# A change to a kernel

A Trainium2 kernel in raw Bass. Each change is traced through the code before it is run; then its result is given, and at the end why.

## The inputs

From the reference program:

~~~python
D_MODEL = 1024
BATCH = 1
SEQ = 256
DEPTH = 2
CTX_LEN = 256
GRID_W = 64
N_DIR = 2
N_BRANCH = 3
BRANCH_WIDTH = 512
RMS_EPS = 1e-6
NEG_INF = -1e30
RWKV_HEAD = 64
RWKV_HEADS = BRANCH_WIDTH // RWKV_HEAD
RWKV_DECAY_LORA = 64
RWKV_A_LORA = 64
RWKV_V_LORA = 32
RWKV_G_LORA = 128
RWKV_LNX_EPS = 64e-5
NA_HEAD = 64
NA_HEADS = BRANCH_WIDTH // NA_HEAD
NA_WIN_R = 8
NA_WIN_C = 16
NA_QC = 16
NA_BAND = NA_QC + NA_WIN_C
NA_NCB = GRID_W // NA_QC
MLSTM_HEADS = 4
MLSTM_DQK = 64
MLSTM_DV = BRANCH_WIDTH // MLSTM_HEADS
MLSTM_CHUNK = 64
GATE_CAP = 15.0
ROPE_ROT = MLSTM_DQK // 4
ROPE_BASE = 10000.0
N_EXPERTS = 64
TOP_K = 8
N_GROUPS = 8
TOPK_GROUPS = 4
D_EXPERT = 128
D_SHARED = 256
ROUTED_SCALE = 2.5
RWKV_COLS = 3 * BRANCH_WIDTH + N_DIR * RWKV_DECAY_LORA + N_DIR * RWKV_A_LORA + RWKV_G_LORA
NA_COLS = 3 * BRANCH_WIDTH
MLSTM_QK = MLSTM_HEADS * MLSTM_DQK
MLSTM_COLS = 2 * MLSTM_QK + 2 * BRANCH_WIDTH + 2 * N_DIR * MLSTM_HEADS
GATE_COLS = N_BRANCH * D_MODEL
~~~

The reference program's inputs, by name, type and shape:

~~~text
x: float32 [1, 256, 1024]
c: float32 [1, 1024]
ctx: float32 [1, 256, 1024]
c_ctx: float32 [1024]
w_ada: float32 [2, 1024, 6144]
b_ada: float32 [2, 6144]
norm1_g: float32 [2, 1024]
norm2_g: float32 [2, 1024]
w_in: float32 [2, 1024, 8080]
rw_mu: float32 [2, 1920]
rw_w0: float32 [2, 2, 512]
rw_w2: float32 [2, 2, 64, 512]
rw_a0: float32 [2, 2, 512]
rw_a2: float32 [2, 2, 64, 512]
rw_k_k: float32 [2, 512]
rw_k_a: float32 [2, 512]
rw_r_k: float32 [2, 8, 64]
rw_g2: float32 [2, 128, 512]
rw_lnx_g: float32 [2, 512]
rw_lnx_b: float32 [2, 512]
rw_v0: float32 [1, 512]
rw_v1: float32 [1, 512, 32]
rw_v2: float32 [1, 32, 512]
na_qn_g: float32 [2, 64]
na_kn_g: float32 [2, 64]
na_rpb: float32 [2, 8, 15, 31]
ml_i_bias: float32 [2, 2, 4]
ml_f_bias: float32 [2, 2, 4]
ml_norm_g: float32 [2, 512]
w_branch: float32 [2, 3, 512, 1024]
w_out: float32 [2, 1024, 1024]
moe_router: float32 [2, 1024, 64]
moe_bias: float32 [2, 64]
moe_w_gate: float32 [2, 64, 1024, 128]
moe_w_up: float32 [2, 64, 1024, 128]
moe_w_down: float32 [2, 64, 128, 1024]
sh_w_gate: float32 [2, 1024, 256]
sh_w_up: float32 [2, 1024, 256]
sh_w_down: float32 [2, 256, 1024]
~~~

## The kernel

This version passes the check below. Parts that the changes do not touch are left out, as marked.

~~~python
from contextlib import ExitStack
import numpy as np
import concourse.bass as bass
from concourse import mybir
F32 = mybir.dt.float32
U32 = mybir.dt.uint32
ALU = mybir.AluOpType
ACT = mybir.ActivationFunctionType
AX = mybir.AxisListType
P = 128
D = 1024
KD = D // P
SEQ = 256
CTX = 256
T = CTX + SEQ
# ... lines 16 to 18 left out
GRID_W = 64
HD = 64
HEADS = C // HD
# ... lines 22 to 32 left out
SLOTS = 128
# ... lines 34 to 36 left out
RING = 8
# ... lines 38 to 49 left out
    at = 0
# ... lines 51 to 59 left out
    at = 0
# ... lines 61 to 69 left out
def constants():
    c = np.zeros((P, NCST), np.float32)
    def put(name, a):
        at, n = CST[name]
# ... lines 74 to 106 left out
    row = np.arange(P)[:, None]
# ... lines 108 to 117 left out
class Signal:
    def __init__(self, sem, base=0):
        self.sem = sem
        self.base = base
    def at(self, n):
        return self.base + n
    def advance(self, n):
        self.base += n
class Kit:
    def __init__(self, nc):
        self.nc, self.free, self.used, self.count = nc, [], [], 0
    def signals(self, *names, fresh=False):
        out = []
        for n in names:
            self.count += 1
            if fresh or not self.free:
                s = Signal(self.nc.alloc_semaphore(f"{n}_{self.count}"))
            else:
                s = self.free.pop(0)
            if not fresh:
                self.used.append(s)
            out.append(s)
        return out
    def end_stage(self):
        self.free += self.used
        self.used = []
    def cst(self, name, rows=P):
        at, n = CST[name]
        return self.cst_sb[0:rows, at:at + n]
    def par(self, l, name, rows=P):
        at, n = PAR[name]
        return self.par_sb[0:rows, l * NPAR + at:l * NPAR + at + n]
ADA_FIRST = 4
ADA_BLOCKS = [(l, b) for l in range(DEPTH) for b in range(12)][ADA_FIRST:]
def finish_modulation(dve, k, l, b, s, psT, turned_view):
    dve.tensor_tensor(k.mod[:, l, s, b * 4:(b + 1) * 4], turned_view, k.par(l, "bada")[:, b * 4:(b + 1) * 4], ALU.add)
def scale_modulation(dve, k, l, b):
    at, g = {2: (1, "n1"), 3: (1, "n1"), 8: (4, "n2"), 9: (4, "n2")}[b]
    for s in range(2):
        last = dve.scalar_tensor_tensor(
# ... lines 158 to 223 stand in the diff
        tmp = ctx.enter_context(nc.sbuf_tensor(f"norm_tmp{l}{which}", [P, KD, T], F32))
# ... lines 225 to 244 stand in the diff
                act.activation(rstd[:, t0:T], ps[:, 0:N], ACT.Sqrt, scale=1.0 / D, bias=k.cst("eps")[:, 0:1]
                               ).then_inc(root_done.sem, 1)
                for c in range(KD):
                    act.wait_ge(scaled.sem, scaled.at(c + 1))
                    for s in range(2):
                        if s * CTX >= t0:
                            last = act.activation(h[:, c, s * CTX:(s + 1) * CTX], tmp[:, c, s * CTX:(s + 1) * CTX],
                                                  ACT.Identity,
                                                  scale=k.mod[:, l, s, scale * KD + c:scale * KD + c + 1],
                                                  bias=k.mod[:, l, s, shift * KD + c:shift * KD + c + 1])
                    last.then_inc(h_done.sem, 1)
            @block.vector
            def _(dve):
                dve.wait_ge(root_done.sem, root_done.at(1))
                dve.reciprocal(rstd[:, t0:T], rstd[:, t0:T])
                dve.drain()
                for c in range(KD):
                    dve.tensor_tensor(tmp[:, c, t0:T], x[:, c, t0:T], rstd[:, t0:T], ALU.mult).then_inc(scaled.sem, 1)
            @block.tensor
            def _(pe):
                for c in range(KD):
                    pe.wait_ge(sq_done.sem, sq_done.at(c + 1))
                    last = pe.matmul(ps[:, 0:N], k.cst("ones"), tmp[:, c, t0:T], start=c == 0, stop=c == KD - 1)
# ... lines 268 to 275 stand in the diff
    NBLK, NB = 10, 6
    ada = ADA_BLOCKS if l == 0 else []
    NA = len(ada)
# ... lines 279 to 290 stand in the diff
        if NA:
            aring = ctx.enter_context(nc.sbuf_tensor("ada_ring2", [P, 3, KD, 512], F32))
            row = ctx.enter_context(nc.sbuf_tensor("mod_row2", [P, 2, P], F32))
# ... lines 294 to 317 stand in the diff
                sp.wait_ge(h_saved.sem, h_saved.at(16))
            @block.tensor
            def _(pe):
                def modulate(a):
                    if a == 0:
                        pe.wait_ge(zeroed.sem, zeroed.at(1))
                    pe.wait_ge(ada_in[a % 3].sem, ada_in[a % 3].at(a // 3 * 16 + 16))
                    if a:
                        pe.wait_ge(ada_out.sem, ada_out.at(a))
                    for c in range(KD):
                        for g in range(4):
                            last = pe.matmul(psA[32 * g:32 * g + 2, 0:P], k.silu[:, c],
                                             aring[:, a % 3, c, g * P:(g + 1) * P], start=c == 0, stop=c == KD - 1)
                    last.then_inc(ada_done.sem, 1)
                def turn(a):
                    pe.wait_ge(ada_out.sem, ada_out.at(a + 1))
                    if a:
                        pe.wait_ge(ada_mod.sem, ada_mod.at(a))
                    pe.transpose(psT[:, 0:P], row[:, a % 2], k.cst("ident")).then_inc(ada_turned.sem, 1)
                for j in range(NBLK):
                    pe.wait_ge(win_in[j % 2].sem, win_in[j % 2].at(j // 2 * 16 + 16))
                    for m in range(4):
                        n = 4 * j + m
                        if n >= NB:
                            pe.wait_ge(tile_out.sem, tile_out.at(n - NB + 1))
                        for c in range(KD):
                            if j < 8:
                                last = pe.matmul(ps[:, n % NB, first(n):T], ring[:, j % 2, c, m * P:(m + 1) * P],
                                                 h[:, c, first(n):T], start=c == 0, stop=c == KD - 1)
                            else:
                                last = pe.matmul(ps[:, n % NB], h[:, c, m * P:(m + 1) * P], ring[:, j % 2, c],
                                                 start=c == 0, stop=c == KD - 1)
                        last.then_inc(tile_done.sem, 1)
                        if NA and m % 2:
                            a = 2 * j + m // 2
                            if a:
                                turn(a - 1)
                            modulate(a)
                if NA:
                    turn(NA - 1)
            @block.scalar
            def _(act):
                def row_out(a):
                    act.wait_ge(ada_done.sem, ada_done.at(a + 1))
                    if a >= 2:
                        act.wait_ge(ada_turned.sem, ada_turned.at(a - 1))
                    act.activation(row[:, a % 2], psA[:, 0:P], ACT.Copy).then_inc(ada_out.sem, 1)
                for n in range(4 * NBLK):
                    act.wait_ge(tile_done.sem, tile_done.at(n + 1))
                    if n < 36:
                        dst = (pr if n < 16 else pn if n < 32 else vna)[:, n % (16 if n < 32 else 4), first(n):T]
                        act.activation(dst, ps[:, n % NB, first(n):T], ACT.Copy).then_inc(tile_out.sem, 1)
                    else:
                        act.activation(vml[:, n % 4, :, 0:P], ps[:, n % NB].rearrange("p (h v) -> p h v", h=ML_HEADS),
                                       ACT.Copy).then_inc(tile_out.sem, 1)
                    if NA and n % 2:
                        row_out(n // 2)
            @block.vector
            def _(dve):
                if l == DEPTH - 1:
                    for n in (*range(R_T, R_T + KC), GD_T):
                        dve.memset(pr[:, n, 0:CTX], 0.0)
                if NA:
                    dve.memset(psA[:], 0.0).then_inc(zeroed.sem, 1)
                for a, (ml, b) in enumerate(ada):
                    dve.wait_ge(ada_turned.sem, ada_turned.at(a + 1))
                    for s in range(2):
                        finish_modulation(dve, k, ml, b, s, psT, psT[:, s:P:32])
                    dve.drain()
# ... lines 387 to 393 stand in the diff
            s.advance(16 * len(range(j, NA, 3)))
def stage_attention(nc, k, l, pn, vna):
    qt0 = 0 if l == 0 else 2
    NP = HEADS // 2
    units = [(hp, qt) for hp in range(NP) for qt in range(qt0, 4)]
    NU = len(units)
    (bias_in, sq_done, qsq_done, ksum_ps, qsum_ps, logged, rk_done, rq_done, normed, s_ps, s_out, max_done, exp_done, t_done,
     pt_out, o_ps, o_scaled, o_turned, o_out) = k.signals(
        "na_bias_in", "na_ksq", "na_qsq", "na_ksum", "na_qsum", "na_log", "na_rk", "na_rq", "na_normed", "na_scores",
        "na_scores_out", "na_max", "na_exp", "na_turned", "na_turned_out", "na_pv", "na_pv_scaled", "na_pv_turned",
        "na_pv_out")
    def nk(v):
        return CTX if units[v][1] < 2 else T
    with ExitStack() as ctx:
        def sb(name, shape):
            return ctx.enter_context(nc.sbuf_tensor(f"na_{name}{l}", shape, F32))
        bias = sb("bias", [P, HEADS, 2, SEQ])
        ksq = sb("ksq", [P, NP, T])
        qsq = sb("qsq", [P, NP, T])
        rk = sb("rk", [P, NP, T])
# ... lines 414 to 421 left out
        psS = ctx.enter_context(nc.psum_tensor(f"na_psS{l}", [P, 4, 512], F32))
        psT = ctx.enter_context(nc.psum_tensor(f"na_psT{l}", [P, 2, 4, P], F32))
        psO = ctx.enter_context(nc.psum_tensor(f"na_psO{l}", [P, 2, 512], F32))
        psQ = psO[:, 0, 0:4 * HEADS].rearrange("p (q h) -> p q h", q=4)
        mixed = psO[:, :, 0:P].rearrange("p b (h n) -> p b h n", h=2)
        with nc.Block(no_gpsimd_drain=True) as block:
            @block.sync
            def _(sp):
                sp.dma_start(bias[:], k.d_nab[l].rearrange("p (h q n) -> p h q n", h=HEADS, q=2)
                             ).then_inc(bias_in.sem, 16)
            @block.scalar
            def _(act):
                for i in range(NP):
                    act.activation(ksq[:, i], pn[:, NK_T + i], ACT.Square).then_inc(sq_done.sem, 1)
# ... lines 436 to 442 left out
                for i in range(NP):
                    act.wait_ge(logged.sem, logged.at(i + 1))
                    act.activation(rk[:, i], rk[:, i], ACT.Exp, scale=-0.5).then_inc(rk_done.sem, 1)
                act.wait_ge(logged.sem, logged.at(NP + 1))
                act.activation(rq[:, qt0:4], rq[:, qt0:4], ACT.Exp, scale=-0.5).then_inc(rq_done.sem, 1)
                def weigh(v):
                    act.wait_ge(max_done.sem, max_done.at(v + 1))
                    for e in range(2):
                        last = act.activation(s[:, v % 3, e, 0:nk(v)], s[:, v % 3, e, 0:nk(v)], ACT.Exp,
                                              bias=neg[:, v, e:e + 1], accum_out=tot[:, v, e:e + 1])
                    last.then_inc(exp_done.sem, 1)
                def turned_out(v):
                    for e in range(2):
# ... lines 456 to 459 left out
                        act.activation(pt[:, e, 0:n], psT[:, e, 0:n], ACT.Copy).then_inc(pt_out.sem, 1)
# ... lines 461 to 474 left out
            def _(dve):
# ... lines 476 to 488 left out
                def scores_out(v):
# ... lines 490 to 493 left out
                    for e in range(2):
                        bank, scale = 2 * (v % 2) + e, rq[:, qt, 2 * hp + e:2 * hp + e + 1]
# ... lines 496 to 504 left out
                def scaled(v):
# ... lines 506 to 519 left out
            def _(pe):
                for i in range(NP):
                    pe.wait_ge(sq_done.sem, sq_done.at(i + 1))
                    pe.matmul(psS[:, i], k.cst("blk"), ksq[:, i], start=True, stop=True).then_inc(ksum_ps.sem, 1)
# ... lines 524 to 539 left out
                def turn(v):
                    pe.wait_ge(exp_done.sem, exp_done.at(v + 1))
                    for e in range(2):
                        if v:
                            pe.wait_ge(pt_out.sem, pt_out.at(2 * v - 1 + e))
                        for j in range(nk(v) // P):
                            last = pe.transpose(psT[:, e, j], s[:, v % 3, e, j * P:(j + 1) * P], k.cst("ident"))
                        last.then_inc(t_done.sem, 1)
                def mix(v):
# ... lines 549 to 578 left out
def stage_mlstm(nc, k, l, pr, pn, vml):
# ... lines 580 to 587 left out
    NG = 3 if l == 0 else 2
    c0 = q0 * P
    with ExitStack() as ctx:
        def sb(name, shape):
            return ctx.enter_context(nc.sbuf_tensor(f"ml_{name}{l}", shape, F32))
        def pp(name, shape):
            return ctx.enter_context(nc.psum_tensor(f"ml_{name}{l}", shape, F32))
# ... lines 595 to 617 left out
        psT = pp("psT", [P, 2, 512])
# ... lines 619 to 628 left out
        with nc.Block(no_gpsimd_drain=True) as block:
            @block.sync
            def _(sp):
                sp.dma_start(mc[:], k.d_mlc).then_inc(cst_in.sem, 16)
            @block.gpsimd
            def _(pool):
                for d in range(2):
                    pool.memset(w[:, d], 0.0)
                pool.memset(vml[:, :, :, P:MV], 1.0).then_inc(zeroed.sem, 1)
            @block.scalar
            def _(act):
# ... lines 640 to 655 left out
                act.wait_ge(zeroed.sem, zeroed.at(1))
# ... lines 657 to 661 left out
                for u, (h, d) in enumerate(units):
                    row = d * 4 + h
                    def diagonal(i):
                        act.wait_ge(arg_done.sem, arg_done.at(u + 1))
                        n, cols = w_at(i, i)
                        return act.activation(w[:, d, n, cols], arg[:, d, i * P:(i + 1) * P], ACT.Exp,
                                              bias=gT[:, i, row:row + 1])
                    def full(i, j):
                        n, cols = w_at(i, j)
                        return act.activation(w[:, d, n, cols], bs[:, d, j * P:(j + 1) * P], ACT.Exp,
                                              bias=gT[:, i, row:row + 1])
# ... lines 673 to 675 left out
                    act.activation(bs[:, d, c0:T], psB[:, c0:T], ACT.Copy).then_inc(bs_done.sem, 1)
# ... lines 677 to 695 left out
            def _(dve):
# ... lines 697 to 720 left out
                dve.tensor_scalar(gc[:], g[:, 0:CTX], F[:, CTX - 1:CTX], None, ALU.add).then_inc(b_done.sem, 1)
                dve.wait_ge(cst_in.sem, cst_in.at(16))
# ... lines 723 to 782 left out
            def _(pe):
# ... lines 784 to 794 left out
                pe.wait_ge(cst_in.sem, cst_in.at(16))
# ... lines 796 to 813 left out
                def mix(u):
# ... lines 815 to 844 left out
def stage_rwkv_features(nc, k, l, pr, sg, aa, kk, ka, g):
# ... lines 846 to 854 left out
    with ExitStack() as ctx:
        def sb(name, shape):
            return ctx.enter_context(nc.sbuf_tensor(f"rf_{name}{l}", shape, F32))
# ... lines 858 to 868 left out
        ps = ctx.enter_context(nc.psum_tensor(f"rf_ps{l}", [P, 4, 512], F32))
# ... lines 870 to 873 left out
        with nc.Block(no_gpsimd_drain=True) as block:
            @block.sync
            def _(sp):
                sp.dma_start(lw[:], k.d_lora[l]).then_inc(w_in.sem, 16)
                if l:
                    sp.dma_start(vf[:], k.d_vf).then_inc(vf_moved.sem, 16)
                else:
                    sp.wait_ge(shifted.sem, shifted.at(NT))
                    sp.dma_start(k.d_vf, pr[:, V_T:V_T + KC]).then_inc(vf_moved.sem, 16)
                    sp.wait_ge(vf_moved.sem, vf_moved.at(16))
            @block.scalar
            def _(act):
# ... lines 886 to 892 left out
                for n, (kind, d, c) in enumerate(jobs):
                    act.wait_ge(lora_done.sem, lora_done.at(n + 1))
                    if kind == "w":
                        last = act.activation(sg[:, d, c], ps[:, n % 4], ACT.Sigmoid,
                                              bias=k.par(l, "w0")[:, d * KC + c:d * KC + c + 1])
                    elif kind == "a":
                        last = act.activation(aa[:, d, c], ps[:, n % 4], ACT.Sigmoid,
                                              bias=k.par(l, "a0")[:, d * KC + c:d * KC + c + 1])
# ... lines 901 to 993 left out
def stage_rwkv_scan(nc, k, l, pr, pn, sg, aa, kk, ka, y):
# ... lines 995 to 998 left out
    sem = [dict(zip(names, k.signals(*[f"scan{d}_{n}" for n in names]))) for d in range(2)]
# ... lines 1000 to 1003 left out
    with ExitStack() as ctx:
        def sb(name, shape):
            return [ctx.enter_context(nc.sbuf_tensor(f"sc_{name}{l}{d}", shape, F32)) for d in range(2)]
# ... lines 1007 to 1019 left out
        at = sb("at", [P, KC, L])
        cm = [pr[:, WD_T:WD_T + 3].rearrange("p a (b c n) -> p (a b) c n", b=2, c=KC),
              ctx.enter_context(nc.sbuf_tensor(f"sc_cm{l}", [P, 6, KC, L], F32))[:]]
# ... lines 1023 to 1028 left out
        S = sb("S", [P, KC, L])
        wl = [sb(f"wl{b}", [P, KC]) for b in range(2)]
        ps = [ctx.enter_context(nc.psum_tensor(f"sc_ps{l}{d}", [P, 4, 512], F32)) for d in range(2)]
# ... lines 1032 to 1042 left out
        psS = [half(d, 2, 1) for d in range(2)]
# ... lines 1044 to 1117 left out
            def _(pool):
                for n in range(1, NST):
                    for d in range(2):
                        operands(pool, d, n)
# ... lines 1122 to 1256 left out
                                last.then_inc(sem[d]["turned"].sem, 1)
# ... lines 1258 to 1305 left out
def stage_rwkv_readout(nc, k, l, pr, aa, ka, g, y):
    (y_sum, mean_ps, cen, sq_done, var_ps, logged, root_done, both_a, bon_in, bon_ps, bon_out, scaled, affine, out_done) = \
        k.signals("ro_ysum", "ro_mean", "ro_centred", "ro_sq", "ro_var", "ro_log", "ro_root", "ro_both_a", "ro_bonus_in",
                  "ro_bonus", "ro_bonus_out", "ro_scaled", "ro_affine", "ro_out")
    t0 = 0 if l == 0 else CTX
    N = T - t0
    with ExitStack() as ctx:
        def sb(name, n):
            return ctx.enter_context(nc.sbuf_tensor(f"ro_{name}{l}", [P, n, N], F32))
# ... lines 1315 to 1318 left out
        with nc.Block(no_gpsimd_drain=True) as block:
            @block.gpsimd
            def _(pool):
                for c in range(KC):
                    pool.tensor_tensor(t1[:, c], aa[:, 0, c, t0:T], aa[:, 1, c, t0:T], ALU.add).then_inc(both_a.sem, 1)
# ... lines 1324 to 1353 left out
            def _(act):
                for c in range(KC):
                    act.wait_ge(cen.sem, cen.at(c + 1))
                    act.activation(sq[:, c], y[:, 0, c, t0:T], ACT.Square).then_inc(sq_done.sem, 1)
                for c in range(KC):
                    act.wait_ge(var_ps.sem, var_ps.at(c + 1))
                    act.activation(root[:, c], psV[:, c, 0:N], ACT.Ln, scale=1.0 / HD, bias=k.cst("eps")[:, 1:2]
                                   ).then_inc(logged.sem, 1)
                for c in range(KC):
                    act.wait_ge(logged.sem, logged.at(c + 1))
                    act.activation(root[:, c], root[:, c], ACT.Exp, scale=-0.5).then_inc(root_done.sem, 1)
                for c in range(KC):
                    act.wait_ge(scaled.sem, scaled.at(c + 1))
                    act.activation(y[:, 0, c, t0:T], y[:, 0, c, t0:T], ACT.Identity, scale=k.par(l, "lg")[:, c:c + 1],
                                   bias=k.par(l, "lb")[:, c:c + 1]).then_inc(affine.sem, 1)
            @block.tensor
            def _(pe):
                for c in range(KC):
                    pe.wait_ge(y_sum.sem, y_sum.at(c + 1))
                    if c >= 2:
                        pe.wait_ge(cen.sem, cen.at(c - 1))
                    pe.matmul(psM[:, c % 2, 0:N], k.cst("blk"), y[:, 0, c, t0:T], start=True, stop=True
                              ).then_inc(mean_ps.sem, 1)
                for c in range(KC):
                    pe.wait_ge(sq_done.sem, sq_done.at(c + 1))
                    pe.matmul(psV[:, c, 0:N], k.cst("blk"), sq[:, c], start=True, stop=True).then_inc(var_ps.sem, 1)
                for c in range(KC):
                    pe.wait_ge(bon_in.sem, bon_in.at(c + 1))
                    if c >= 2:
                        pe.wait_ge(bon_out.sem, bon_out.at(c - 1))
                    pe.matmul(psB[:, c % 2, 0:N], k.cst("blk"), bon[:, c], start=True, stop=True
                              ).then_inc(bon_ps.sem, 1)
# ... lines 1386 to 1388 left out
def stage_merge(nc, k, l, pr, pn, x, h, t0, x_source):
    N = T - t0
    (bw0, bw1, gw0, gw1, wo_in, x_in, hx_in, g_done, g_out, y_done, y_out, merged, o_done, x_done) = k.signals(
        "mg_b_in0", "mg_b_in1", "mg_g_in0", "mg_g_in1", "mg_wo_in", "mg_x_in", "mg_hx_in", "mg_gate", "mg_gate_out", "mg_y",
        "mg_y_out", "mg_merged", "mg_o", "mg_x")
    b_in, g_in = (bw0, bw1), (gw0, gw1)
    NG, NB = 3 * KD, 3 * KC
    with ExitStack() as ctx:
        ring = ctx.enter_context(nc.sbuf_tensor(f"mg_ring{l}", [P, 2, NG + NB, P], F32))
# ... lines 1398 to 1406 left out
            def _(sp):
                def load_branch(m):
                    sp.dma_start(ring[:, m % 2, NG:], k.d_mg[l, m].rearrange("p (k n) -> p k n", n=P)[:, NG:]
                                 ).then_inc(b_in[m % 2].sem, 16)
                def load_gates(m):
                    sp.dma_start(ring[:, m % 2, 0:NG], k.d_mg[l, m].rearrange("p (k n) -> p k n", n=P)[:, 0:NG]
                                 ).then_inc(g_in[m % 2].sem, 16)
                load_branch(0)
                sp.dma_start(h[:, :, t0:T], k.d_h[:, :, t0:T]).then_inc(hx_in.sem, 16)
                load_gates(0)
                load_gates(1)
                load_branch(1)
                sp.dma_start(wo[:], k.d_wo[l]).then_inc(wo_in.sem, 16)
                sp.dma_start(x[:, :, t0:T], x_source[:, :, t0:T]).then_inc(x_in.sem, 16)
                for m in range(2, KD):
                    sp.wait_ge(g_done.sem, g_done.at(3 * (m - 1)))
                    load_gates(m)
                    sp.wait_ge(y_done.sem, y_done.at(3 * (m - 1)))
                    load_branch(m)
# ... lines 1426 to 1462 left out
            def _(act):
                for m in range(KD):
                    if m:
                        act.wait_ge(merged.sem, merged.at(m))
                    for b in range(3):
                        act.wait_ge(g_done.sem, g_done.at(3 * m + b + 1))
                        act.activation(gate[:, b, 0:N], psG[:, b, 0:N], ACT.Sigmoid).then_inc(g_out.sem, 1)
# ... lines 1470 to 1501 left out
def stage_moe(nc, k, l, x, t0, gj, ring, h):
    N = T - t0
    NTT = N // P
    NE, GS = E_ROUTED, E_ROUTED // GROUPS
# ... lines 1506 to 1520 left out
    with ExitStack() as ctx:
        def sb(name, shape, dt=F32):
            return ctx.enter_context(nc.sbuf_tensor(f"rt_{name}{l}", shape, dt))
# ... lines 1524 to 1574 left out
        psT = ctx.enter_context(nc.psum_tensor(f"xp_psT{l}", [P, 2, KD, SLOTS], F32))
        psG = ctx.enter_context(nc.psum_tensor(f"xp_psG{l}", [P, 2, 512], F32))
        psY = ctx.enter_context(nc.psum_tensor(f"xp_psY{l}", [P, 2, 512], F32))
        bank = psT[:].rearrange("p s (q c) n -> p (s q) (c n)", q=2)
        psS = bank[:, 0, 0:NTT * NE].rearrange("p (t e) -> p t e", e=NE)
# ... lines 1580 to 1600 left out
        with nc.Block() as block:
# ... lines 1602 to 1604 left out
            def _(sp):
# ... lines 1606 to 1616 left out
                with sp.Fori(0, R) as r:
                    for u, (pair, n, e0) in enumerate(UNITS):
                        for s in range(1 + pair):
# ... lines 1620 to 1626 left out
                            which = sp.value_load(perm[0:1, at:at + 1], min_val=0, max_val=NE - 1)
# ... lines 1628 to 1631 left out
            def _(pool):
# ... lines 1633 to 1635 left out
                pool.memset(k.scratch[:, 3:4], 0.0).then_inc(out1.sem, 1)
# ... lines 1637 to 1641 left out
                def gather(r, u):
                    pool.wait_ge(turned.sem, rows_free(r, u))
# ... lines 1644 to 1672 left out
            def _(pe):
# ... lines 1674 to 1706 left out
                pe.matmul(psKey, k.cst("ones", NE), dg[:], start=True, stop=True).then_inc(key_ps.sem, 1)
# ... lines 1708 to 1734 left out
                with pe.Fori(0, R) as r:
                    def turn(u):
                        pe.wait_ge(g_in[u % AHEAD].sem, rows_in(r, u))
                        if u == 1:
                            pe.wait_ge(gj_done.sem, gj_done.at(1))
                        for c in range(KD):
                            last = pe.transpose(psT[:, u % 2, c], xg[:, u % AHEAD, c * P:(c + 1) * P], k.cst("ident"))
                        last.then_inc(turned.sem, 1)
# ... lines 1743 to 1756 left out
                    def flip(u):
# ... lines 1758 to 1760 left out
                        pe.transpose(psG[:, u % 2, 2 * P:3 * P], a[:, u % 2], k.cst("ident")).then_inc(flipped.sem, 1)
# ... lines 1762 to 1790 left out
            def _(act):
                act.wait_ge(scored.sem, scored.at(1))
                act.activation(sc[:], psS, ACT.Sigmoid).then_inc(score_out.sem, 1)
                for tt in range(NTT):
                    for q in range(2):
# ... lines 1796 to 1798 left out
                        act.activation(ht[:, tt % 2, q * 4:q * 4 + 4], psH[:, q], ACT.Copy).then_inc(ht_out.sem, 1)
# ... lines 1800 to 1804 left out
                with act.Fori(0, R) as r:
                    def tokens_out(u):
                        act.wait_ge(turned.sem, n_at(r, u) + AHEAD + 1)
# ... lines 1808 to 1816 left out
                    def rows_out(u):
                        act.wait_ge(y_done.sem, n_at(r, u) + NU + 1)
                        act.wait_ge(stored[u % OUT].sem, out_free(r, u))
                        act.activation(y[:, u % OUT, 0:512], psY[:, 0], ACT.Copy).then_inc(out0.sem, 1)
# ... lines 1821 to 1830 left out
            def _(dve):
# ... lines 1832 to 1906 left out
                dve.tensor_scalar(dg[:], k.cst("ident", NE)[:, 0:NE], key[0:NE], None, ALU.mult).then_inc(keyed.sem, 1)
# ... lines 1908 to 1984 left out
                with dve.Fori(0, R) as r:
# ... lines 1986 to 1994 left out
                    def rows_out(u):
                        dve.wait_ge(y_done.sem, n_at(r, u) + NU + 1)
                        dve.wait_ge(stored[u % OUT].sem, out_free(r, u))
                        dve.tensor_copy(y[:, u % OUT, 512:D], psY[:, 1]).then_inc(out1.sem, 1)
# ... lines 1999 to 2031 left out
def stage_combine(nc, k, l, x, t0, gj):
    N = T - t0
    NTT = N // P
    SL, PER = 4, 2
    NL = NTT * TOP_K // PER
    y_in = k.signals(*[f"cb_y{j}" for j in range(SL)])
    summed, turned, x_done, out_done = k.signals("cb_summed", "cb_turned", "cb_x", "cb_out")
    with ExitStack() as ctx:
        yg = ctx.enter_context(nc.sbuf_tensor(f"cb_yg{l}", [P, SL, PER, D], F32))
        acc = ctx.enter_context(nc.sbuf_tensor(f"cb_acc{l}", [P, 2, D], F32))
        ps = ctx.enter_context(nc.psum_tensor(f"cb_ps{l}", [P, 2, KD, P], F32))
        d_y = k.d_y.rearrange("(t p g j) n -> t g p j n", p=P, g=TOP_K // PER, j=PER)
        with nc.Block() as block:
            @block.sync
            def _(sp):
                for m in range(NL):
                    if m >= SL:
                        sp.wait_ge(summed.sem, summed.at(PER * (m - SL + 1)))
                    sp.dma_start(yg[:, m % SL], d_y[m // (NL // NTT), m % (NL // NTT)]).then_inc(y_in[m % SL].sem, 16)
                if l == DEPTH - 1:
                    sp.wait_ge(x_done.sem, x_done.at(NTT))
                    sp.dma_start(k.d_out, x[:, :, CTX:T]).then_inc(out_done.sem, 16)
                    sp.wait_ge(out_done.sem, out_done.at(16))
            @block.vector
            def _(dve):
                def residual(tt):
                    dve.wait_ge(turned.sem, turned.at(tt + 1))
# ... lines 2059 to 2065 left out
                for tt in range(NTT):
                    for j in range(TOP_K):
# ... lines 2068 to 2071 left out
                        row = yg[:, m % SL, j % PER]
# ... lines 2073 to 2084 left out
            def _(pe):
                for tt in range(NTT):
                    pe.wait_ge(summed.sem, summed.at(8 * (tt + 1)))
                    if tt >= 2:
                        pe.wait_ge(x_done.sem, x_done.at(tt - 1))
                    for c in range(KD):
                        last = pe.transpose(ps[:, tt % 2, c], acc[:, tt % 2, c * P:(c + 1) * P], k.cst("ident"))
                    last.then_inc(turned.sem, 1)
        for j in range(SL):
            y_in[j].advance(16 * NL // SL)
        for s, n in zip((summed, turned, x_done, out_done), (8 * NTT, NTT, NTT, 16 * (l == DEPTH - 1))):
            s.advance(n)
def hybrid_backbone_kernel(nc, d):
    k = Kit(nc)
    k.d_cst, k.d_par, k.d_mlc, k.d_xin, k.d_c, k.d_ada = (d[n] for n in ("cst", "par", "mlc", "xin", "c", "ada"))
    k.d_win, k.d_mg, k.d_wo, k.d_lora, k.d_nab = (d[n] for n in ("win", "mg", "wo", "lora", "nab"))
    k.d_rt, k.d_moe, k.d_out = d["rt"], d["moe"], d["out"]
    k.d_x = nc.dram_tensor("x_keep", (P, KD, T), F32).ap()
    k.d_h = nc.dram_tensor("h_keep", (P, KD, T), F32).ap()
    k.d_vf = nc.dram_tensor("v_first", (P, KC, T), F32).ap()
    k.d_ht = nc.dram_tensor("h_rows", (T, D), F32).ap()
    k.d_y = nc.dram_tensor("y_rows", (T * TOP_K, D), F32).ap()
    with ExitStack() as top:
        def keep(name, shape, dt=F32):
            return top.enter_context(nc.sbuf_tensor(name, shape, dt))
        k.cst_sb = keep("cst", [P, NCST])
        k.par_sb = keep("par", [P, DEPTH * NPAR])
# ... lines 2112 to 2119 stand in the diff
            t0 = 0 if l < DEPTH - 1 else CTX
            with ExitStack() as lay:
                pr = lay.enter_context(nc.sbuf_tensor(f"pr{l}", [P, 16, T], F32))
# ... lines 2123 to 2130 stand in the diff
                    stage_attention(nc, k, l, pn, vna)
                    k.end_stage()
                    stage_mlstm(nc, k, l, pr, pn, vml)
                    k.end_stage()
                with ExitStack() as rw:
                    def big(name, shape):
                        return rw.enter_context(nc.sbuf_tensor(f"{name}{l}", shape, F32))
                    sg = big("decay", [P, 2, KC, T])
                    aa = big("aa", [P, 2, KC, T])
                    kk = big("kkn", [P, KC, T])
                    ka = big("kka", [P, KC, T])
                    g = big("gg", [P, KC, T])
                    stage_rwkv_features(nc, k, l, pr, sg, aa, kk, ka, g)
                    k.end_stage()
                    stage_rwkv_scan(nc, k, l, pr, pn, sg, aa, kk, ka, sg)
                    k.end_stage()
                    stage_rwkv_readout(nc, k, l, pr, aa, ka, g, sg)
                    k.end_stage()
                with nc.sbuf_tensor(f"h2_{l}", [P, KD, T], F32) as h:
                    stage_merge(nc, k, l, pr, pn, x, h, t0, k.d_x if l else k.d_xin)
                    k.end_stage()
            NTT = (T - t0) // P
            with nc.sbuf_tensor(f"gj{l}", [P, NTT * 8], F32) as gj:
                with nc.sbuf_tensor(f"moe_ring{l}", [P, RING, 3 * KD, P], F32) as ring:
                    h = ring[:, RING - 4:RING - 2].rearrange("p s c n -> p (s c n)")[:, 0:KD * T].rearrange(
                        "p (c t) -> p c t", c=KD)
                    stage_norm(nc, k, l, 2, x, h, t0)
                    k.end_stage()
                    stage_moe(nc, k, l, x, t0, gj, ring, h)
                    k.end_stage()
                stage_combine(nc, k, l, x, t0, gj)
                k.end_stage()
def layout(i):
# ... lines 2164 to 2179 left out
    blocks = [r, kk, v, np.concatenate([lora, gt], -1), nq, nk_, np.concatenate([mq, mk], -1), mo, nv, mv]
# ... lines 2181 to 2207 left out
    row, col = t // GRID_W, t % GRID_W
# ... lines 2209 to 2240 left out
~~~

## The check

Each version is built for the chip and then run in the instruction-level simulator with its race detector on. The run must end, and the outputs must be finite and agree with the reference within bounds. A version can fail by a data race, a semaphore race, a deadlock, NaN or inf, wrong values, a read of memory that it has not written, or a refusal by the build. The simulator fills memory that was never written with NaN and refuses most reads of bytes that still belong to an earlier tile. The race detector takes semaphore waits and drains, with what follows from them, as order. Queue order serves between TensorE's matmuls and transposes, except in the row-tile case below; on another engine it does not order a compute instruction's write after an earlier compute instruction's read, whatever the distance. It also counts as data races, when nothing orders them, two engines on one PSUM bank and 32-partition quadrant, reads included; two matmuls from different row tiles of one tiling mode into one bank and quadrant; and two Pool instructions in which different Q7 cores both read or both write the same 16 partitions, the cores being counted from each operand's start partition. A wait on an engine's compute instruction covers its earlier compute instructions. Most reads of SBUF or PSUM bytes last written under another tensor's name are refused, padding included.

## Change 1, to the kernel above

~~~diff
--- before.py
+++ after.py
@@ -158,66 +158,112 @@
             out=k.mod[:, l, s, b * 4:(b + 1) * 4], in0=k.mod[:, l, s, b * 4:(b + 1) * 4], scalar=1.0,
             in1=k.par(l, g)[:, b * 4 - at * KD:(b + 1) * 4 - at * KD], op0=ALU.add, op1=ALU.mult)
     return last
-def stage_modulation(nc, k):
-    cst_in, silu, zeroed, block_done, row_out, turned, *ada_in = k.signals(
-        "ada_cst_in", "ada_silu", "ada_zeroed", "ada_block", "ada_row", "ada_turned",
-        *[f"ada_in{j}" for j in range(ADA_FIRST)])
+def load_projection(sp, k, l, j):
+    sp.dma_start(k.win_ring[:, j % 2], k.d_win[l, j].rearrange("p (k n) -> p k n", k=KD)
+                 ).then_inc(k.win_in[j % 2].sem, 16)
+def stage_start(nc, k, x, h, pr):
+    (cst_in, x_in0, x_in1, silu, zeroed, block_done, row_out, turned, ready, sq_done, sum_done, root_done, scaled, *ada_in) = \
+        k.signals(
+            "start_cst_in", "start_x_in0", "start_x_in1", "ada_silu", "ada_zeroed", "ada_block", "ada_row", "ada_turned",
+            "start_modulation", "start_sq", "start_sum", "start_root", "start_scaled",
+            *[f"ada_in{j}" for j in range(ADA_FIRST)])
+    x_in = (x_in0, x_in1)
     with ExitStack() as ctx:
-        ring = ctx.enter_context(nc.sbuf_tensor("ada_ring", [P, ADA_FIRST, KD, 512], F32))
+        tmp = ctx.enter_context(nc.sbuf_tensor("start_tmp", [P, KD, T], F32))
+        rstd = ctx.enter_context(nc.sbuf_tensor("start_rstd", [P, T], F32))
+        ring = ctx.enter_context(nc.sbuf_tensor("ada_ring", [P, 2, KD, 512], F32))
         cv = ctx.enter_context(nc.sbuf_tensor("cv", [P, KD, 2], F32))
         sg = ctx.enter_context(nc.sbuf_tensor("cv_sig", [P, KD, 2], F32))
-        row = ctx.enter_context(nc.sbuf_tensor("mod_row", [P, 512], F32))
-        ps = ctx.enter_context(nc.psum_tensor("mod_ps", [P, 512], F32))
-        psT = ctx.enter_context(nc.psum_tensor("modT_ps", [P, 4, P], F32))
+        row = ctx.enter_context(nc.sbuf_tensor("mod_row", [P, 2, P], F32))
+        psS = ctx.enter_context(nc.psum_tensor("start_ps", [P, 512], F32))
+        ps = ctx.enter_context(nc.psum_tensor("mod_ps", [P, 2, 512], F32))
+        psT = ctx.enter_context(nc.psum_tensor("modT_ps", [P, ADA_FIRST, P], F32))
+        blocks = [pr[:, 0:8].rearrange("p a t -> p (a t)").rearrange("p (k n) -> p k n", k=KD),
+                  pr[:, 8:16].rearrange("p a t -> p (a t)").rearrange("p (k n) -> p k n", k=KD), ring[:, 0], ring[:, 1]]
         with nc.Block(no_gpsimd_drain=True) as block:
             @block.sync
             def _(sp):
                 sp.dma_start(cv[:], k.d_c).then_inc(cst_in.sem, 16)
-                for j in range(ADA_FIRST):
-                    sp.dma_start(ring[:, j], k.d_ada[0, j].rearrange("p (k n) -> p k n", k=KD)
-                                 ).then_inc(ada_in[j].sem, 16)
                 sp.dma_start(k.cst_sb[:], k.d_cst).then_inc(cst_in.sem, 16)
                 sp.dma_start(k.par_sb[:], k.d_par).then_inc(cst_in.sem, 16)
+                for i in range(2):
+                    sp.dma_start(x[:, 4 * i:4 * i + 4], k.d_xin[:, 4 * i:4 * i + 4]).then_inc(x_in[i].sem, 16)
+                for j in range(ADA_FIRST):
+                    sp.dma_start(blocks[j], k.d_ada[0, j].rearrange("p (k n) -> p k n", k=KD)).then_inc(ada_in[j].sem, 16)
+                load_projection(sp, k, 0, 0)
+                load_projection(sp, k, 0, 1)
             @block.scalar
             def _(act):
                 act.wait_ge(cst_in.sem, cst_in.at(48))
                 act.activation(sg[:], cv[:], ACT.Sigmoid).then_inc(silu.sem, 1)
-                act.wait_ge(block_done.sem, block_done.at(1))
-                act.activation(row[:], ps[:], ACT.Copy).then_inc(row_out.sem, 1)
+                for c in range(KD):
+                    act.wait_ge(x_in[c // 4].sem, x_in[c // 4].at(16))
+                    act.activation(tmp[:, c], x[:, c], ACT.Square).then_inc(sq_done.sem, 1)
+                act.wait_ge(sum_done.sem, sum_done.at(1))
+                act.activation(rstd[:], psS[:], ACT.Sqrt, scale=1.0 / D, bias=k.cst("eps")[:, 0:1]).then_inc(root_done.sem, 1)
+                for j in range(ADA_FIRST):
+                    act.wait_ge(block_done.sem, block_done.at(j + 1))
+                    if j >= 2:
+                        act.wait_ge(turned.sem, turned.at(j - 1))
+                    act.activation(row[:, j % 2], ps[:, j % 2, 0:P], ACT.Copy).then_inc(row_out.sem, 1)
+                act.wait_ge(scaled.sem, scaled.at(KD))
+                act.wait_ge(ready.sem, ready.at(1))
+                for c in range(KD):
+                    act.activation(h[:, c, 0:CTX], tmp[:, c, 0:CTX], ACT.Identity, scale=k.mod[:, 0, 0, KD + c:KD + c + 1],
+                                   bias=k.mod[:, 0, 0, c:c + 1])
             @block.tensor
             def _(pe):
+                pe.wait_ge(cst_in.sem, cst_in.at(48))
+                for c in range(KD):
+                    pe.wait_ge(sq_done.sem, sq_done.at(c + 1))
+                    last = pe.matmul(psS[:], k.cst("ones"), tmp[:, c], start=c == 0, stop=c == KD - 1)
+                last.then_inc(sum_done.sem, 1)
                 pe.wait_ge(silu.sem, silu.at(2))
                 pe.wait_ge(zeroed.sem, zeroed.at(1))
+                def turn(j):
+                    pe.wait_ge(row_out.sem, row_out.at(j + 1))
+                    pe.transpose(psT[:, j], row[:, j % 2], k.cst("ident")).then_inc(turned.sem, 1)
                 for j in range(ADA_FIRST):
                     pe.wait_ge(ada_in[j].sem, ada_in[j].at(16))
-                for c in range(KD):
-                    for j in range(ADA_FIRST):
-                        last = pe.matmul(ps[32 * j:32 * j + 2], k.silu[:, c], ring[:, j, c], start=c == 0,
-                                         stop=c == KD - 1)
-                last.then_inc(block_done.sem, 1)
-                pe.wait_ge(row_out.sem, row_out.at(1))
-                for q in range(4):
-                    last = pe.transpose(psT[:, q], row[:, q * P:(q + 1) * P], k.cst("ident"))
-                last.then_inc(turned.sem, 1)
+                    if j >= 2:
+                        pe.wait_ge(row_out.sem, row_out.at(j - 1))
+                    for c in range(KD):
+                        for g in range(4):
+                            last = pe.matmul(ps[32 * g:32 * g + 2, j % 2, 0:P], k.silu[:, c],
+                                             blocks[j][:, c, g * P:(g + 1) * P], start=c == 0, stop=c == KD - 1)
+                    last.then_inc(block_done.sem, 1)
+                    turn(j)
             @block.vector
             def _(dve):
                 dve.memset(ps[:], 0.0).then_inc(zeroed.sem, 1)
                 dve.wait_ge(silu.sem, silu.at(1))
                 dve.tensor_tensor(k.silu[:], sg[:], cv[:], ALU.mult).then_inc(silu.sem, 1)
-                dve.wait_ge(turned.sem, turned.at(1))
-                for s in range(2):
-                    for b in range(ADA_FIRST):
-                        finish_modulation(dve, k, 0, b, s, psT, psT[:, :, 32 * b + s])
+                dve.wait_ge(root_done.sem, root_done.at(1))
+                dve.reciprocal(rstd[:], rstd[:])
+                dve.drain()
+                for c in range(KD):
+                    dve.tensor_tensor(tmp[:, c], x[:, c], rstd[:], ALU.mult).then_inc(scaled.sem, 1)
+                for b in range(ADA_FIRST):
+                    dve.wait_ge(turned.sem, turned.at(b + 1))
+                    for s in range(2):
+                        finish_modulation(dve, k, 0, b, s, psT, psT[:, b, s:P:32])
                 dve.drain()
                 for b in (2, 3):
                     scale_modulation(dve, k, 0, b)
-        for s, n in zip((cst_in, silu, zeroed, block_done, row_out, turned), (48, 2, 1, 1, 1, 1)):
+                dve.drain()
+                dve.memset(k.scratch[:, 0:1], 0.0).then_inc(ready.sem, 1)
+                for c in range(KD):
+                    dve.tensor_scalar(h[:, c, CTX:T], tmp[:, c, CTX:T], k.mod[:, 0, 1, KD + c:KD + c + 1],
+                                      k.mod[:, 0, 1, c:c + 1], ALU.mult, ALU.add)
+        for s, n in zip((cst_in, x_in0, x_in1, silu, zeroed, block_done, row_out, turned, ready, sq_done, sum_done, root_done,
+                         scaled),
+                        (48, 16, 16, 2, 1, ADA_FIRST, ADA_FIRST, ADA_FIRST, 1, KD, 1, 1, KD)):
             s.advance(n)
         for s in ada_in:
             s.advance(16)
-def stage_norm(nc, k, l, which, x, h, t0, x_source=None, x_home=None):
-    sq_done, sum_done, root_done, scaled, h_done, x_in, x_saved = k.signals(
-        "norm_sq", "norm_sum", "norm_root", "norm_scaled", "norm_h", "norm_x_in", "norm_x_saved")
+def stage_norm(nc, k, l, which, x, h, t0, x_home=None):
+    sq_done, sum_done, root_done, scaled, h_done, x_saved = k.signals(
+        "norm_sq", "norm_sum", "norm_root", "norm_scaled", "norm_h", "norm_x_saved")
     N = T - t0
     shift, scale = (0, 1) if which == 1 else (3, 4)
     with ExitStack() as ctx:
@@ -225,20 +271,15 @@
         rstd = ctx.enter_context(nc.sbuf_tensor(f"norm_rstd{l}{which}", [P, T], F32))
         ps = ctx.enter_context(nc.psum_tensor(f"norm_ps{l}{which}", [P, 512], F32))
         with nc.Block(no_gpsimd_drain=True) as block:
-            if x_source is not None:
-                @block.sync
-                def _(sp):
-                    for c in range(KD):
-                        sp.dma_start(x[:, c], x_source[:, c]).then_inc(x_in.sem, 16)
             if x_home is not None:
                 @block.sync
                 def _(sp):
+                    load_projection(sp, k, l, 0)
+                    load_projection(sp, k, l, 1)
                     sp.dma_start(x_home, x[:]).then_inc(x_saved.sem, 16)
                     sp.wait_ge(x_saved.sem, x_saved.at(16))
             @block.scalar
             def _(act):
-                if x_source is not None:
-                    act.wait_ge(x_in.sem, x_in.at(16 * KD))
                 for c in range(KD):
                     act.activation(tmp[:, c, t0:T], x[:, c, t0:T], ACT.Square).then_inc(sq_done.sem, 1)
                 act.wait_ge(sum_done.sem, sum_done.at(1))
@@ -268,8 +309,6 @@
                 last.then_inc(sum_done.sem, 1)
         for s, n in zip((sq_done, sum_done, root_done, scaled, h_done), (KD, 1, 1, KD, KD)):
             s.advance(n)
-        if x_source is not None:
-            x_in.advance(16 * KD)
         if x_home is not None:
             x_saved.advance(16)
 def stage_projection(nc, k, l, h, pr, pn, vna, vml):
@@ -279,12 +318,11 @@
     late = {R_T + c for c in range(KC)} | {GD_T} | {16 + t for t in (*range(NQ_T, NQ_T + 4), MQ_T, MQ_T + 1, *range(MO_T, MO_T + 4))}
     def first(n):
         return CTX if l == DEPTH - 1 and n in late else 0
-    win0, win1, tile_done, tile_out, h_saved, ada0, ada1, ada2, zeroed, ada_done, ada_out, ada_turned, ada_mod = k.signals(
-        "win_in0", "win_in1", "win_tile", "win_out", "h_saved", "ada_in0", "ada_in1", "ada_in2", "ada_zeroed",
+    tile_done, tile_out, h_saved, ada0, ada1, ada2, zeroed, ada_done, ada_out, ada_turned, ada_mod = k.signals(
+        "win_tile", "win_out", "h_saved", "ada_in0", "ada_in1", "ada_in2", "ada_zeroed",
         "ada_block", "ada_row", "ada_turned", "ada_mod")
-    win_in, ada_in = (win0, win1), (ada0, ada1, ada2)
+    win_in, ada_in, ring = k.win_in, (ada0, ada1, ada2), k.win_ring
     with ExitStack() as ctx:
-        ring = ctx.enter_context(nc.sbuf_tensor(f"win_ring{l}", [P, 2, KD, 512], F32))
         ps = ctx.enter_context(nc.psum_tensor(f"win_ps{l}", [P, NB, 512], F32))
         psA = ctx.enter_context(nc.psum_tensor(f"win_psA{l}", [P, 512], F32))
         psT = ctx.enter_context(nc.psum_tensor(f"win_psT{l}", [P, 512], F32))
@@ -294,24 +332,19 @@
         with nc.Block(no_gpsimd_drain=True) as block:
             @block.sync
             def _(sp):
-                def load(j):
-                    sp.dma_start(ring[:, j % 2], k.d_win[l, j].rearrange("p (k n) -> p k n", k=KD)
-                                 ).then_inc(win_in[j % 2].sem, 16)
                 def load_ada(a):
                     if a < NA:
                         if a >= 3:
                             sp.wait_ge(ada_done.sem, ada_done.at(a - 2))
                         sp.dma_start(aring[:, a % 3], k.d_ada[ada[a][0], ada[a][1]].rearrange("p (k n) -> p k n", k=KD)
                                      ).then_inc(ada_in[a % 3].sem, 16)
-                load(0)
-                load(1)
                 sp.dma_start(k.d_h, h[:]).then_inc(h_saved.sem, 16)
                 load_ada(0)
                 load_ada(1)
                 for j in range(2, NBLK):
                     load_ada(2 * j - 2)
                     sp.wait_ge(tile_done.sem, tile_done.at(4 * (j - 1)))
-                    load(j)
+                    load_projection(sp, k, l, j)
                     load_ada(2 * j - 1)
                 for a in range(2 * NBLK - 2, NA):
                     load_ada(a)
@@ -387,7 +420,7 @@
                     if b in (2, 3, 8, 9):
                         scale_modulation(dve, k, ml, b)
                     dve.memset(k.scratch[:, 0:1], 0.0).then_inc(ada_mod.sem, 1)
-        for s, n in zip((win0, win1, tile_done, tile_out, h_saved, zeroed, ada_done, ada_out, ada_turned, ada_mod),
+        for s, n in zip((*win_in, tile_done, tile_out, h_saved, zeroed, ada_done, ada_out, ada_turned, ada_mod),
                         (80, 80, 40, 40, 16, NA > 0, NA, NA, NA, NA)):
             s.advance(n)
         for j, s in enumerate(ada_in):
@@ -2112,8 +2145,7 @@
         k.mod = keep("mod", [P, DEPTH, 2, 6 * KD])
         k.scratch = keep("scratch", [P, 8])
         k.silu = keep("cv_silu", [P, KD, 2])
-        stage_modulation(nc, k)
-        k.end_stage()
+        k.win_in = k.signals("win_in0", "win_in1", fresh=True)
         pn = keep("pn", [P, 16, T])
         x = pn[:, NK_T:NK_T + KD]
         for l in range(DEPTH):
@@ -2123,8 +2155,12 @@
                 with ExitStack() as mix:
                     vna = mix.enter_context(nc.sbuf_tensor(f"vna{l}", [P, 4, C], F32))
                     vml = mix.enter_context(nc.sbuf_tensor(f"vml{l}", [P, 4, ML_HEADS, MV], F32))
+                    k.win_ring = mix.enter_context(nc.sbuf_tensor(f"win_ring{l}", [P, 2, KD, 512], F32))
                     with nc.sbuf_tensor(f"h1_{l}", [P, KD, T], F32) as h:
-                        stage_norm(nc, k, l, 1, x, h, 0, x_source=None if l else k.d_xin, x_home=k.d_x if l else None)
+                        if l:
+                            stage_norm(nc, k, l, 1, x, h, 0, x_home=k.d_x)
+                        else:
+                            stage_start(nc, k, x, h, pr)
                         k.end_stage()
                         stage_projection(nc, k, l, h, pr, pn, vna, vml)
                         k.end_stage()
~~~

### Trace

1. The diff, hunk by hunk.
   - `load_projection`: a new helper that loads into `k.win_ring[:, j % 2]` and raises `k.win_in[j % 2]` by 16.
   - `stage_start` replaces `stage_modulation` and layer 0's norm. SBUF: `start_tmp`, `start_rstd`, a two-slot `ada_ring`, `mod_row` [P,2,P]. PSUM: `start_ps`, two-bank `mod_ps`, and `modT_ps` [P,4,P]. Ada blocks 0 and 1 land in `pr`.
   - `stage_norm` loses `x_source` and `x_in`; with `x_home` it first issues two projection loads.
   - `stage_projection` takes its ring and `win_in` from `k`; `load(0)` and `load(1)` are gone.
   - The top level makes `k.win_in` fresh signals, allocates `win_ring{l}` in `mix`, and chooses the start or norm stage by layer.

2. Do the early projection loads keep their counts? Slot 0 gets j = 0, 2, 4, 6, 8: five loads, 80. Slot 1 gets j = 1, 3, 5, 7, 9: also 80. PE waits `win_in[j % 2].at(j // 2 * 16 + 16)`: 16 for j=0, 48 for j=4 and 80 for j=9. The stage advances both by 80, and layer 1 then starts at base 80. `fresh=True` keeps the pair out of `used`, so `end_stage` cannot hand them to another stage while loads are in flight. For j=2 the reload waits `tile_done.at(4)`, after PE read slot 0. Two loads never share an unfinished count on one slot, because the reload follows PE's wait on the previous one. This closes.

3. Who owns the ring bytes? `win_ring{l}` is entered before `h1_{l}` and lives through the projection, so `start_tmp`, `ada_ring` and the rest sit elsewhere. The name written by DMA is the one that PE reads. The ring also stays live through attention and mLSTM. Growth there is 32 KiB per partition, and the tensors in the left-out lines prevent a total.

4. Stage start, SBUF that can be counted: `pr` 32 KiB, `pn` 32, `vna` 8, `vml` about 8, `win_ring` 32, `h` 16, `start_tmp` 16, `start_rstd` 2, `ada_ring` 32, `mod_row` 1: about 179 KiB plus constants. The projection with its 48 KiB `aring` has about 177. The constants' widths are left out, but about 29 KiB remains below the roughly 208 KiB usable. PSUM takes 1 + 2 + 1 = 4 of 8 banks.

5. Constants and x. Three DMAs raise `cst_in` to 48; ACT and PE wait for 48. DVE reaches `k.par` only after `silu.at(1)`, which ACT raised after that wait. Each x half has its own signal, and ACT waits `x_in[c // 4].at(16)`: c=0 on half 0, c=4 and c=7 on half 1. DVE reads x after `root_done`, which follows all the squares. Ordered.

6. The norm chain. PE waits `sq_done` 1, then 5, then 8, and writes `psS` at N=512, one bank. ACT reads it after `sum_done` 1 and writes `rstd`. DVE waits `root_done`, takes the reciprocal in place, drains, and overwrites `tmp[:, c]`. Could that overwrite meet PE's read? `last.then_inc(sum_done.sem, 1)` covers PE's earlier matmuls, and ACT's root comes after it. Closed.

7. Ada blocks. `pr[:, 0:8]` has 8 × 512 = 4096 elements, which is KD × 512. Blocks 0 and 1 use `pr`, and blocks 2 and 3 use `ring[:, 0]` and `ring[:, 1]`; no slot is reused. Each has its own completion signal. The projection writes `pr` only after PE has consumed these blocks in the prior stage.

8. `mod_ps`: DVE zeroes both banks and raises `zeroed`, for which PE waits. The four groups g write partitions 0, 32, 64, 96 plus two each, columns 0 to 127. The Trainium skill's page on PSUM says `first_mm` clears a bank only over the quadrants written, so the interleaved starts at c=0 do not disturb each other. The rows outside each pair keep the zeros, so ACT's full copy reads no NaN.
   j=0 uses bank 0, j=1 bank 1. At j=2 PE waits `row_out.at(1)`, after ACT copied block 0; at j=3 it waits for 2. ACT reuses `row[:, 0]` at j=2 after `turned.at(1)`, and `row[:, 1]` at j=3 after `turned.at(2)`. Both rotations close.

9. `modT_ps` is [P,4,128] fp32: 512 × 4 = 2048 bytes, exactly one bank for all four blocks. PE's side is:
   `pe.wait_ge(row_out.sem, row_out.at(j + 1))`
   `pe.transpose(psT[:, j], row[:, j % 2], ...)`.
   DVE's side is:
   `dve.wait_ge(turned.sem, turned.at(b + 1))`, then reads of `psT[:, b, s:P:32]` for s=0 and 1.
   The columns are disjoint, but does anything keep DVE's read of b=0 away from PE's transpose of j=1?

10. Follow the orders. DVE's read of b=0 comes after `turned` 1. PE's j=1 transpose comes after `row_out` 2, which ACT raises after `block_done` 2, which PE raises after its own matmuls and `ada_in[1]`. ACT's loop for j=0 and 1 waits for nothing from DVE; at j=2 and 3 it adds only a wait for `turned`, from PE. DVE's later signal `ready` is awaited by ACT after the whole row loop, and PE never awaits it. `scaled` is likewise awaited by ACT only after that loop. So no chain runs from DVE's b=0 read to PE's j=1 write, and none runs back, since DVE awaits only value 1.
    The same holds for b=1 against j=2 and b=2 against j=3; the last, b=3 after `turned` 4, has no later transpose. The removed version issued all transposes before the single `turned`, which kept the readers apart. The projection holds its own `turn(a)` with `ada_mod.at(a)`; `stage_start` has no counterpart.

11. Does the collision rule reach this pair? The transpose writes all 128 partitions and DVE reads all 128, so every quadrant of the bank is shared. The Trainium skill's PSUM page states that TensorE writing and VectorE reading one bank and quadrant collide even at disjoint columns. The check names this as a data race.

12. The remaining places. DVE drains between finishing `mod`, scaling it, and using it or raising `ready`. ACT writes `h[:, c, 0:CTX]` after `scaled` 8 and `ready` 1; DVE writes the other half. In layer 1 the norm stage still waits `x_saved` at 16. `stage_start` advances match: 48, 16, 16, 2, 1, 4, 4, 4, 1, 8, 1, 1, 8.

13. Semaphore counts and names close, and no new wait lacks its increment. The one open pair is PE's transpose into `psT[:, j + 1]` against DVE's read of `psT[:, b]` in the same bank. It is unordered by the printed waits on every schedule, so the first failure expected is a PSUM bank data race in `stage_start`.

Verdict before the run: it fails with a data race (chance of passing: 4 in 100).

### Result

The version failed with a data race.

~~~text
PsumBankConflict: PSUM bank conflict (core 0): PE WRITE(modT_ps) and the earlier DVE READ(modT_ps) both use PSUM bank 3, partitions 0-31, and nothing orders them: the earlier instruction is DVE instruction #13 and engine PE is only synchronized with DVE instructions through #2.
Prior Instruction I-286 : DVE TensorTensor out=[dt.float32@mod_set+48:[[192, 128], [1, 4]]] in=[dt.float32@modT_ps_set+1:[[512, 128], [32, 4]], dt.float32@par_set+16:[[254, 128], [1, 4]]] op=AluOpType.add 
Current Instruction I-195 :  PE Matmult wait:S[ada_row_9]>=2 out=[dt.float32@modT_ps_set+128:[[512, 128], [1, 128]]] in=[dt.float32@cst_set:[[2889, 128], [1, 128]], dt.float32@mod_row_set+128:[[256, 128], [1, 128]]] start_tensor_calc=True stop_tensor_calc=True is_transpose=True tile_size=(128, 128) tile_position=(0, 0)  update:S[ada_turned_10]++1
~~~

## Trying a fix

Step 10 found this: PE's write at `modT_ps_set+128`, waiting `ada_row_9`>=2, is `turn(1)`; DVE #13, reading `modT_ps_set+1`, is block 0, `s=1`. PE knows DVE only through #2. A repair must order them or separate banks; separate banks need no new count.

~~~diff
--- before.py
+++ after.py
@@ -178,5 +178,5 @@
         psS = ctx.enter_context(nc.psum_tensor("start_ps", [P, 512], F32))
         ps = ctx.enter_context(nc.psum_tensor("mod_ps", [P, 2, 512], F32))
-        psT = ctx.enter_context(nc.psum_tensor("modT_ps", [P, ADA_FIRST, P], F32))
+        psT = ctx.enter_context(nc.psum_tensor("modT_ps", [P, ADA_FIRST, 512], F32))
         blocks = [pr[:, 0:8].rearrange("p a t -> p (a t)").rearrange("p (k n) -> p k n", k=KD),
                   pr[:, 8:16].rearrange("p a t -> p (a t)").rearrange("p (k n) -> p k n", k=KD), ring[:, 0], ring[:, 1]]
@@ -223,5 +223,5 @@
                 def turn(j):
                     pe.wait_ge(row_out.sem, row_out.at(j + 1))
-                    pe.transpose(psT[:, j], row[:, j % 2], k.cst("ident")).then_inc(turned.sem, 1)
+                    pe.transpose(psT[:, j, 0:P], row[:, j % 2], k.cst("ident")).then_inc(turned.sem, 1)
                 for j in range(ADA_FIRST):
                     pe.wait_ge(ada_in[j].sem, ada_in[j].at(16))
~~~

Each transposed block now has its own bank, written once and read by DVE only after `turned.at(b + 1)`, so no later transpose can meet that read. DVE's view `psT[:, b, s:P:32]` stays within the 128 written columns. PSUM becomes 1 + 2 + 4 = 7 of 8 banks, and the projection stage already fills 8, so it fits. No semaphore changes. The remaining risk is a second fault hidden behind this one, such as SBUF space in left-out lines. Chance of passing: 90 in 100.

The patched version passed the check.

The run confirms the cause and that seven banks suffice; it was not repeated on a chip. Both edited lines passed together, and neither was tested alone. The patch cures the fault: PE's next transpose and DVE's read no longer share a bank, and no order is added. It gives up three PSUM banks and keeps the per-block overlap and the early loads. The projection's `turn(a)` already waits for `ada_mod`, so it needs no mending.

## Why change 1 failed

The rule is that two engines may not touch one PSUM bank and quadrant unordered, even in different columns; the check and the Trainium skill's PSUM page both give it. The removed `stage_modulation` was protected by its one `turned` increment, raised after all four transposes.

A chip would be exposed too: that page measures PE writes against VectorE reads as error 1004, with mostly wrong data for the reader, when they overlap in time. This kernel on a chip: not run.

The trace in hindsight. The trace's forecast was right, by the right cause. Steps 9 to 11 decided it, and they hold. The patched version leaves the shared loads, the fresh `win_in` signals, the two-bank `mod_ps` and the reuse of `pr` as they were, so its pass settles those doubts for the simulator. Step 4 rested on left-out widths; the message prints rows of 2889, 254 and 192 elements, 13340 bytes together, which fits its remaining 29 KiB or so.

To carry over. When a batch of PE transposes followed by one signal becomes a transpose and a signal per block, work out the bytes of the PSUM tile and check that DVE's read of one block is ordered, before or after, against each of PE's writes of the other blocks into the same bank and quadrant, even at disjoint columns.
